# A change to a kernel

A Trainium2 kernel in Tile. Each change is traced through the code before it is run; then its result is given, and at the end why.

## The inputs

From the reference program:

~~~python
D_MODEL = 1024
BATCH = 1
SEQ = 512
DEPTH = 1
MIX_WIDTH = D_MODEL
RET_HEADS = 4
RET_DK = MIX_WIDTH // (2 * RET_HEADS)
RET_DV = MIX_WIDTH // (2 * RET_HEADS)
RET_WIDTH = RET_HEADS * RET_DV
RET_CHUNK = 128
DIFF_HEADS = 4
DIFF_DQK = MIX_WIDTH // (4 * DIFF_HEADS)
DIFF_DV = 2 * DIFF_DQK
DIFF_WIDTH = DIFF_HEADS * DIFF_DV
Q_BLOCK = 128
IN_SPLITS = [RET_HEADS * RET_DK, RET_HEADS * RET_DK, RET_WIDTH, RET_WIDTH,
             DIFF_HEADS * 2 * DIFF_DQK, DIFF_HEADS * 2 * DIFF_DQK, DIFF_WIDTH]
IN_COLS = sum(IN_SPLITS)
IN_OFFSETS = [int(o) for o in np.cumsum(IN_SPLITS)[:-1]]
PEER_HEADS = 8
PEER_TOPK = 16
N_KEYS = 128
N_EXPERTS = N_KEYS * N_KEYS
PEER_DQ = 256
PEER_TOKEN_BLOCK = 128
RMS_EPS = 1e-6
NEG_INF = -1e30
CHUNK = 64
EPS = 1e-6
N_HEADS_A = 8
N_KV_A = 2
HEAD_DIM = 64
ROT_DIM = HEAD_DIM // 4
ROPE_THETA = 500000.0
N_IDX_HEADS = 8
IDX_DIM = 32
IDX_ROT_DIM = IDX_DIM // 4
TOPK_MAX = 256
WIDTH_A = N_HEADS_A * HEAD_DIM
N_POOL_GROUPS = 4
def setup_inputs(seed=0):
    out = dict(first_inputs(seed))
    for name, value in second_inputs(seed + 1).items():
        if name != "x":
            out[name + "_2"] = value
    return out
def setup_inputs(seed=0):
    import zlib
    import numpy as np
    out = dict(_drawn_inputs(seed))
    spreads = {}
    factors = {'diff_lambda': 6.481,
     'diff_subln_g': 3.642,
     'norm_ffn_g': 3.312,
     'norm_g_2': 5.734,
     'merge_bias_2': 8.0,
     'q_norm_g_2': 8.0,
     'k_norm_g_2': 8.0}
    for name, (base, spread) in spreads.items():
        noise = np.random.default_rng([zlib.crc32(name.encode()), seed]).standard_normal(out[name].shape)
        drawn = base * np.exp(spread * noise) if base else spread * noise
        out[name] = __import__('jax').numpy.asarray(drawn.astype(out[name].dtype))
    for name, factor in factors.items():
        out[name] = (out[name] * factor).astype(out[name].dtype)
    return out
~~~

## The kernel

This version passes the check below. Parts that the changes do not touch are left out, as marked.

~~~python
from contextlib import ExitStack
import numpy as np
import concourse.bass as bass
import concourse.tile as tile
from concourse import mybir
F32 = mybir.dt.float32
F32R = mybir.dt.float32r
BF16 = mybir.dt.bfloat16
F16 = mybir.dt.float16
I32 = mybir.dt.int32
U32 = mybir.dt.uint32
AF = mybir.ActivationFunctionType
OP = mybir.AluOpType
AX = mybir.AxisListType
P = 128
D = 1024
T = 512
NT = T // P
EPS = 1e-6
NEG = -1e30
GONE = -3e38
TWO_PI = 2.0 * np.pi
LI = 0.8 - 0.6 * float(np.exp(-0.0))
def shape_constants():
    r = np.arange(P, dtype=np.float64)
    d = np.arange(T, dtype=np.float64)
    parts = {"ident": np.eye(P)}
# ... lines 28 to 34 left out
    dist = r[:, None] - (d[None, :] - (T - P))
    parts["ali"] = np.where(dist >= 0, -dist, NEG)
    parts["row"] = np.tile(np.arange(float(P)), (P, 1))
    half = r // 64
    parts["blk"] = np.where(half[None, :] <= half[:, None], 0.0, NEG)
    parts["iota"] = np.tile(np.arange(16.0), (P, 1))
    fa = np.float32(500000.0) ** (-np.arange(8, dtype=np.float32) / np.float32(8))
    fi = np.float32(500000.0) ** (-np.arange(4, dtype=np.float32) / np.float32(4))
    parts["freq"] = np.tile(np.concatenate([fa, fi]).astype(np.float32), (P, 1))
    cnt = np.stack([1.0 / np.minimum(np.arange(16) + 1, w) for w in (2, 4, 8, 16)])
    parts["icnt"] = np.tile(cnt.reshape(1, -1), (P, 1))
    at, out = {}, []
    n = 0
    for k, v in parts.items():
        v = np.asarray(v, np.float32)
        at[k] = (n, v.shape[1])
        n += v.shape[1]
        out.append(v)
    return np.ascontiguousarray(np.concatenate(out, axis=1)), at
def bcast_rows(ap, n):
    return bass.AP(tensor=ap.tensor, offset=ap.offset, ap=[[0, P], [1, n]])
class Net:
    def __init__(self, tc, ctx, a, const_at, dbg=None):
        self.tc, self.nc, self.ctx, self.a = tc, tc.nc, ctx, a
        self.dbg = dbg or {}
        self.const_at = const_at
        nc = self.nc
        pool = lambda name, bufs=1, **k: ctx.enter_context(tc.tile_pool(name=name, bufs=bufs, **k))
# ... lines 63 to 66 left out
        self.ident = self.const(self.keep, "ident")
        self.xs, self.ei, self.gw, self.s = {}, {}, {}, {}
        self.xd = [self.dram.tile([P, D], F32, name=f"xd{t}") for t in range(NT)]
        self.xnd = {t: self.dram.tile([P, D], F32, name=f"xnd{t}") for t in GATHER}
        self.half = self.keep.tile([P, 16], F32, name="half")
        nc.gpsimd.memset(self.half, -0.5)
        self.turn = 0
        self.whole = True
    def load(self, pool, ts, src):
        for t in ts:
            xt = pool.tile([P, D], F32, name=f"x{t % 3}")
            self.nc.sync.dma_start(xt, src(t))
            self.xs[t] = xt
    def const(self, pool, name):
        o, n = self.const_at[name]
        t = pool.tile([P, n], F32, name="c_" + name)
        self.nc.sync.dma_start(t, self.a["consts"][:, o:o + n])
        return t
    def row(self, pool, ap, n, name, **k):
        t = pool.tile([P, n], F32, name=name, **k)
        self.nc.sync.dma_start(t, bcast_rows(ap, n))
        return t
    def show(self, name, ap, idx=None):
        if name in self.dbg:
            o = self.a["dbg_" + name]
            self.nc.sync.dma_start(o if idx is None else o[idx], ap)
    def acc(self):
        return self.ps.tile([P, 512], F32, name="acc", bufs=4)
    def sc(self):
        return self.ps.tile([P, 512], F32, name="sc", bufs=2)
    def sa(self, i):
        return self.acc() if i % 2 else self.sc()
    def tr(self):
        return self.ps.tile([P, 4, P], F32, name="tr", bufs=2)
    def split(self, hi, lo, src, eng=None):
        self.nc.scalar.activation(hi, src, AF.Copy)
        (eng or self.nc.vector).tensor_tensor(lo, src, hi.bitcast(F32), OP.subtract)
    def rstd(self, ss, n, width):
        nc = self.nc
        ms = self.wk.tile([P, 16], F32, name="ms", bufs=3)
        nc.vector.tensor_scalar(ms[:, :n], ss, 1.0 / width, EPS, op0=OP.mult, op1=OP.add)
        r = self.wk.tile([P, 16], F32, name="rstd", bufs=3)
        nc.gpsimd.tensor_tensor(r[:, :n], ms[:, :n], self.half[:, :n], OP.pow)
        return r
    def norm(self, out, x, g, scratch=None):
        nc = self.nc
        ss = self.wk.tile([P, 1], F32, name="ss", bufs=3)
        nc.scalar.activation(out if scratch is None else scratch, x, AF.Square, accum_out=ss)
        r = self.rstd(ss, 1, D)
        nc.vector.scalar_tensor_tensor(out, x, r[:, :1], g, op0=OP.mult, op1=OP.mult)
    def tsplit(self, hl, src, k0, i, bank=None):
        nc = self.nc
        for j in range(0, src.shape[1] // P, 4):
            p = (bank or self.tr)()
            for c in range(4):
                nc.tensor.transpose(p[:, c, :], src[:, (j + c) * P:(j + c + 1) * P], self.ident)
            at = (slice(None), slice(k0 + j, k0 + j + 4), slice(i * P, (i + 1) * P))
            if len(hl) == 1:
                nc.scalar.activation(hl[0][at], p, AF.Copy)
            else:
                self.split(hl[0][at], hl[1][at], p)
    def pair(self, n):
        if n == 1 and self.whole:
            return self.tp.tile([P, 8, P], F32, name="Tall"),
        hi = self.tp.tile([P, 8, n * P], F32R, name="Thi", padded_shape=[P, 8, self.tpn * P])
        lo = self.tp.tile([P, 8, n * P], F32R, name="Tlo", padded_shape=[P, 8, self.tpn * P])
        return hi, lo
    def weights(self, w, c0, n, nk, whole=False):
        nc = self.nc
        v = lambda b: b[:, :2 * n].rearrange("p (a n) -> p a n", a=2)
        for kk in range(0, nk, 2):
            raw = v(self.ws.tile([P, D], F32, name="raw", bufs=self.nraw))
            nc.sync.dma_start(raw, w[kk * P:(kk + 2) * P, c0:c0 + n].rearrange("(a p) n -> p a n", p=P))
            parts = [raw]
            if not whole:
                parts = [v(self.ws.tile([P, D], F32R, name=x, bufs=3)) for x in ("whi", "wlo")]
                self.turn += 1
                self.split(*parts, raw, nc.gpsimd if self.turn % self.lo_of[1] < self.lo_of[0] else None)
            for i in range(2):
                yield kk + i, [x[:, i, :] for x in parts]
    @staticmethod
    def passes(x, w):
        if len(x) == 1:
            return [(x[0], w[0])]
        return [(x[0], w[0]), (x[0], w[1]), (x[1], w[0])]
    def proj(self, hl, w, c0, n, nk, ntile, evac, k0=0):
        ps = [self.acc() for _ in range(ntile)]
        for k, parts in self.weights(w, c0, n, nk, len(hl) == 1):
            for i in range(ntile):
                ws = self.passes([x[:, k0 + k, i * P:(i + 1) * P] for x in hl], parts)
                for q, (x, y) in enumerate(ws):
                    self.nc.tensor.matmul(ps[i][:, :n], x, y, start=k == 0 and q == 0,
                                          stop=k == nk - 1 and q == len(ws) - 1)
        for i in range(ntile):
            evac(i, ps[i][:, :n])
    def projT(self, hl, w, c0, ntile, dst, scales, pool):
        nc = self.nc
        ncol = ntile * P
        if ntile == 1 and len(hl) == 2:
            def evac(i, p):
                t = pool.tile([P, 512], F32, name="pjt")
                nc.scalar.activation(t, p, AF.Copy)
                q = self.tr()
                for c in range(4):
                    nc.tensor.transpose(q[:, c, :], t[:, c * P:(c + 1) * P], self.ident)
                if len(set(scales)) == 1:
                    nc.scalar.activation(dst, q, AF.Copy, scale=scales[0])
                else:
                    for c in range(4):
                        nc.scalar.activation(dst[:, c, :], q[:, c, :], AF.Copy, scale=scales[c])
            self.proj(hl, w, c0, 512, 8, 1, evac)
            return
        ps = [self.acc() for _ in range(4)]
        for k, parts in self.weights(w, c0, 512, 8, len(hl) == 1):
            for c in range(4):
                ws = self.passes([x[:, c * P:(c + 1) * P] for x in parts], [x[:, k, :] for x in hl])
                for q, (x, y) in enumerate(ws):
                    nc.tensor.matmul(ps[c][:, :ncol], x, y, start=k == 0 and q == 0, stop=k == 7 and q == len(ws) - 1)
        for c in range(4):
            nc.scalar.activation(dst[:, c, :], ps[c][:, :ncol], AF.Copy, scale=scales[c])
    def mixer_setup(self, pool):
# ... lines 188 to 190 left out
        self.rkT = pool.tile([P, 4, T], F32, name="rkT")
        self.dkT = pool.tile([P, 4, T], F32, name="dkT")
        self.rv = pool.tile([P, NT, 512], F32, name="rv")
        self.dv = pool.tile([P, NT, 512], F32, name="dv")
        gs = self.row(pool, a["diff_subln_g"], P, "g_sub")
        nc.vector.tensor_scalar(gs, gs, 1.0 - LI, None, op0=OP.mult)
        self.gs = gs
        lam = pool.tile([P, 4], F32, name="lam")
        with self.tc.tile_pool(name="lp", bufs=1) as lpp:
            lp = self.row(lpp, a["diff_lambda"], 256, "lp")
            scr = lpp.tile([P, 64], F32, name="scr")
            for i in range(2):
# ... lines 203 to 207 left out
        nc.vector.tensor_tensor(lam[:, 1:2], lam[:, 3:4], lam[:, 2:3], OP.subtract)
        nc.vector.tensor_scalar(lam[:, 1:2], lam[:, 1:2], -LI, None, op0=OP.add)
        self.lam = lam
    def mixer(self, ts):
# ... lines 212 to 214 left out
        t0 = ts[0]
        cols = slice(t0 * P, (t0 + n) * P)
        slopes = [2.0 ** (-8.0 * (h + 1) / 4) for h in range(4)]
        hl = self.pair(n)
        self.load(self.xe, ts, lambda t: self.a["x"][0, t * P:(t + 1) * P, :])
        g = self.row(self.hn, self.a["norm_mix_g"], D, "grow")
        for i, t in enumerate(ts):
            h = self.hn.tile([P, D], F32, name="h")
            self.norm(h, self.xs[t], g)
            self.tsplit(hl, h, 0, i)
        with tc.tile_pool(name="mq", bufs=1) as mq, tc.tile_pool(name="mw", bufs=2) as mw:
            dqT = mq.tile([P, 4, n * P], F32, name="dqT")
            mix = mq.tile([P, n, D], F32, name="mixed")
            def put(dst, i0=0, f=AF.Copy):
                return lambda i, p: nc.scalar.activation(dst[:, i0 + i, :], p, f)
# ... lines 230 to 233 left out
            def front(i, t, h):
                w_ = (t + 1) * P
                pe = []
                sm = mw.tile([P, 2], F32, name="sm", bufs=3)
# ... lines 238 to 247 left out
            def back(i, t, h):
                if h == 0:
                    heads[0] = mw.tile([P, 512], F32, name="heads", bufs=1)
                aT = self.transposed(mw, soft.pop((i, h)), t + 1)
                o = self.sc()
                for j in range(t + 1):
                    nc.tensor.matmul(o[:, 0:P], aT[:, j, :], self.dv[:, j, h * P:(h + 1) * P], start=j == 0, stop=j == t)
                nc.scalar.activation(heads[0][:, h * P:(h + 1) * P], o[:, 0:P], AF.Copy)
                if h == 3:
                    self.headnorm(heads[0], lambda h: self.gs, mix[:, i, 512:1024])
            self.staged([(i, t, h) for i, t in enumerate(ts) for h in range(4)], front, back)
            qT = mq.tile([P, 4, n * P], F32, name="rqT")
            sg = mq.tile([P, n, 512], F32, name="sg")
# ... lines 261 to 265 left out
            for i, t in enumerate(ts):
# ... lines 267 to 269 left out
                for h in range(4):
# ... lines 271 to 274 left out
                    pt = mw.tile([P, w_], F32, name="PT", padded_shape=[P, T])
# ... lines 276 to 282 left out
            for c in (0, 512):
                def add(i, p):
                    x = self.xs[ts[i]][:, c:c + 512]
                    nc.vector.tensor_tensor(x, p, x, OP.add)
# ... lines 287 to 289 left out
    def expo(self, pool, s, bias, n, sm, name, scale=1.0, bufs=2):
        nc = self.nc
        e = pool.tile([P, n], F32, name=name, padded_shape=[P, T], bufs=bufs)
        mx = pool.tile([P, 1], F32, name="mx", bufs=4)
        nc.vector.tensor_tensor_reduce(e, s, bias, -scale, -GONE, OP.add, OP.min, accum_out=mx)
        nc.scalar.activation(e, e, AF.Exp, bias=mx, scale=-1.0, accum_out=sm)
        return e
    def transposed(self, pool, src, n):
        nc = self.nc
        p = self.tr()
        for j in range(n):
            nc.tensor.transpose(p[:, j, :], src[:, j * P:(j + 1) * P], self.ident)
        t = pool.tile([P, n, P], F32, name="aT", padded_shape=[P, 4, P])
        nc.scalar.activation(t, p[:, :n, :], AF.Copy)
        return t
    def headnorm(self, o, scale, dst):
        nc = self.nc
        ss = self.wk.tile([P, 4], F32, name="hss", bufs=3)
        for h in range(4):
            s = slice(h * P, (h + 1) * P)
            nc.scalar.activation(dst[:, s], o[:, s], AF.Square, accum_out=ss[:, h:h + 1])
        r = self.rstd(ss, 4, P)
        for h in range(4):
            s = slice(h * P, (h + 1) * P)
            nc.vector.scalar_tensor_tensor(dst[:, s], o[:, s], r[:, h:h + 1], scale(h), op0=OP.mult, op1=OP.mult)
    def top16(self, lists):
        nc = self.nc
        for r in (slice(0, 8), slice(8, 16)):
            for v, ix, src in lists:
                nc.vector.max(v[:, r], src)
            for v, ix, src in lists:
                nc.vector.max_index(ix[:, r], v[:, r], src)
            if r.start == 0:
                for v, ix, src in lists:
                    nc.vector.match_replace(src, v[:, r], src, GONE)
    def select_setup(self, pool):
        nc = self.nc
        iota = self.const(pool, "iota")
        self.iota = self.keep.tile([P, 16], BF16, name="iotab")
        nc.vector.tensor_copy(self.iota, iota)
        self.skT = pool.tile([P, 16, P], F32, name="skT")
        with self.tc.tile_pool(name="skp", bufs=2) as skp:
            for j in range(0, 16, 4):
                sk = skp.tile([P, 4, P], F32, name="sk")
# ... lines 334 to 338 left out
    def scores(self, ts, sp, sw):
# ... lines 340 to 343 left out
        for i, t in enumerate(ts):
            xn = sw.tile([P, D], F32, name="xnt", bufs=1)
            self.norm(xn, self.xs[t], g)
            self.tsplit(hl, xn, 0, i)
            if t in GATHER:
                nc.sync.dma_start(self.xnd[t], xn)
            nc.sync.dma_start(self.xd[t], self.xs[t])
        for t in ts:
            st = sp.tile([P, 16, P], F32, name=f"s{t}", bufs=1)
            self.s[t] = st
        for b in range(4):
            qT = sw.tile([P, 4, n * P], F32, name="pqT")
            self.projT(hl, a["peer_wq"][0], b * 512, n, qT, [1.0] * 4, sw)
            for i, t in enumerate(ts):
                p = self.sc()
                for j in range(4):
                    nc.tensor.matmul(p[:, j * P:(j + 1) * P], qT[:, j, i * P:(i + 1) * P],
                                     self.skT[:, 4 * b + j, :], start=True, stop=True)
                nc.scalar.activation(self.s[t][:, 4 * b:4 * b + 4, :].rearrange("p a b -> p (a b)"), p, AF.Copy)
        return hl
    def select(self, t, sw, idx):
        nc = self.nc
        full = [P, 8, 16, 16]
        flat = lambda x: x.rearrange("p a b -> p (a b)")
        v = sw.tile([P, 8, 2, 16], F32, name="v")
        ix = sw.tile([P, 8, 2, 16], U32, name="ix")
        self.top16([(v[:, h, q, :], ix[:, h, q, :], self.s[t][:, 2 * h + q, :]) for h in range(8) for q in range(2)])
        cand = sw.tile([P, 8, 136], F32, name="cand", bufs=1)
        nc.vector.tensor_tensor(cand[:, :, 0:128].rearrange("p h (a b) -> p h a b", b=16),
                                v[:, :, 0, 0:8, None].to_broadcast([P, 8, 8, 16]),
                                v[:, :, 1, None, :].to_broadcast([P, 8, 8, 16]), OP.add)
        nc.vector.tensor_tensor(cand[:, :, 128:136], v[:, :, 0, 8:16],
                                v[:, :, 1, 0:1].to_broadcast([P, 8, 8]), OP.add)
        cv = sw.tile([P, 8, 16], F32, name="cv")
        ci = sw.tile([P, 8, 16], U32, name="ci")
        self.top16([(cv[:, h, :], ci[:, h, :], cand[:, h]) for h in range(8)])
        ixb = sw.tile([P, 8, 2, 16], BF16, name="ixb", bufs=1)
        nc.vector.tensor_copy(ixb, ix)
        cu = sw.tile([P, 3, 8, 16], U32, name="cu", bufs=1)
# ... lines 383 to 385 left out
        cf = sw.tile([P, 3, 8, 16], F32, name="cf", bufs=1)
        nc.vector.tensor_copy(cf, cu)
        ab = sw.tile([P, 2, 8, 16], BF16, name="ab", bufs=1)
        d = sw.tile([P, 8, 16], F32, name="d", bufs=1)
        nc.vector.scalar_tensor_tensor(flat(d), flat(cf[:, 2]), -120.0, flat(cf[:, 0]), op0=OP.add, op1=OP.subtract)
        nc.vector.scalar_tensor_tensor(flat(d), flat(cf[:, 2]), 127.5, flat(d), op0=OP.is_gt, op1=OP.mult)
        nc.vector.tensor_tensor(ab[:, 0], cf[:, 0], d, OP.add)
        nc.vector.scalar_tensor_tensor(flat(ab[:, 1]), flat(cf[:, 2]), 127.5, flat(cf[:, 1]), op0=OP.is_lt, op1=OP.mult)
        fnd = sw.tile([P, 3, 8, 16], F32, name="fnd", bufs=2)
        for q in range(2):
            oh = sw.tile([P, 8, 16, 16], BF16, name="oh", bufs=1)
            nc.vector.tensor_tensor(oh, ab[:, q, :, :, None].to_broadcast(full),
                                    self.iota[:, None, None, :].to_broadcast(full), OP.is_equal)
            nc.vector.tensor_tensor(oh, oh, ixb[:, :, q, None, :].to_broadcast(full), OP.mult)
            nc.vector.tensor_reduce(fnd[:, q], oh, AX.X, OP.add)
        gw = self.ga.tile([P, 8, 16], F32, name=f"gw{t}", bufs=1) if t in GATHER else fnd[:, 2]
        sm = sw.tile([P, 8], F32, name="gsm")
        f3 = [P, 8, 16]
        nc.vector.tensor_tensor(gw, cv, cv[:, :, 0:1].to_broadcast(f3), OP.subtract)
        nc.scalar.activation(gw, gw, AF.Exp)
        nc.vector.tensor_reduce(sm, gw, AX.X, OP.add)
        nc.vector.reciprocal(sm, sm)
        nc.vector.tensor_tensor(gw, gw, sm[:, :, None].to_broadcast(f3), OP.mult)
        self.show("gw", flat(gw), slice(t * P, (t + 1) * P))
        if t in GATHER:
            ei = self.ga.tile([P, P], I32, name=f"ei{t}", bufs=1)
            nc.vector.scalar_tensor_tensor(ei, flat(fnd[:, 0]), 128.0, flat(fnd[:, 1]), op0=OP.mult, op1=OP.add)
            self.ei[t], self.gw[t] = ei, flat(gw)
        else:
            p = self.wide()
            for j in range(3):
                nc.tensor.transpose(p[:, j, :], flat(fnd[:, j]), self.ident)
            o = DENSE.index(t) * P
            nc.scalar.activation(idx[:, 0:3, o:o + P], p[:, 0:3, :], AF.Copy)
            nc.scalar.activation(idx[:, 3, o:o + P], p[:, 0, :], AF.Copy, scale=-1.0)
            nc.scalar.activation(idx[:, 4, o:o + P], p[:, 2, :], AF.Copy, scale=-1.0)
    def gather(self, t, hold):
        nc, a = self.nc, self.a
        ei, gw = self.ei[t], self.gw[t]
        act = self.ga.tile([P, P], F32, name="act")
        xn = self.ga.tile([P, D], F32, name="gx", bufs=1)
        nc.sync.dma_start(xn, self.xnd[t])
        for k in range(P):
            r = self.fetch(a["peer_u"][0], ei, k, k >= hold)
            nc.vector.scalar_tensor_tensor(r, r, 1.0, xn, op0=OP.mult, op1=OP.mult, accum_out=act[:, k:k + 1])
        nc.scalar.activation(act, act, AF.Gelu)
        nc.vector.tensor_tensor(act, act, gw, OP.mult)
        x = self.ga.tile([P, D], F32, name="gx", bufs=1)
        nc.sync.dma_start(x, self.xd[t])
        for k in range(P):
            r = self.fetch(a["peer_v"][0], ei, k, P + k >= hold)
            nc.vector.scalar_tensor_tensor(x, r, act[:, k:k + 1], x, op0=OP.mult, op1=OP.add)
        nc.sync.dma_start(self.xd[t], x)
        self.show("x2", x, slice(t * P, (t + 1) * P))
    def fetch(self, src, ei, k, hold):
        r = self.ga.tile([P, D], F32, name="rows", bufs=ROWS)
        with self.tc.issue_after(self.mark) if hold else ExitStack():
            self.nc.gpsimd.indirect_dma_start(out=r, out_offset=None, in_=src,
                                              in_offset=bass.IndirectOffsetOnAxis(ap=ei[:, k:k + 1], axis=0))
        return r
    def spread(self, idx, sa, sb, gb):
        nc = self.nc
        row = self.const(gb, "row")
        for t in range(0, sa.shape[2], 4):
            p = self.acc()
            for i in range(4):
                u = t + i
                i1, i2, g, mi1, mg = (idx[:, q, u:u + 1] for q in range(5))
                B = gb.tile([P, P], F32, name="B", bufs=AB)
                A = gb.tile([P, P], F32, name="A", bufs=AB)
                (nc.gpsimd if u % BP[1] < BP[0] else nc.vector).tensor_scalar(B, row, i2, None, op0=OP.is_equal)
                if u % AA[1] < AA[0]:
                    nc.scalar.activation(A, row, AF.Abs, bias=mi1)
                    nc.scalar.activation(A, A, AF.Relu, bias=g, scale=mg)
                else:
                    nc.vector.tensor_scalar(A, row, i1, g, op0=OP.is_equal, op1=OP.mult)
                self.last = nc.tensor.matmul(p[:, i * P:(i + 1) * P], B, A, start=True, stop=True)
            g = p.rearrange("p (t a) -> p a t", t=4)
            d = sa[:, :, t:t + 4]
            nc.vector.tensor_tensor(d, d, g[:, 0:EARLY, :], OP.mult)
            nc.scalar.activation(sb[:, :, t:t + 4], g[:, EARLY:, :], AF.Copy)
            if t == HOLD:
                self.sb_last = sb[:, 0, t:t + 1]
                self.hold(gb)
    def wide(self):
        return self.ps.tile([P, 4, P], F32, name="acc", bufs=4)
    def up(self, e, hl, nt, dst, pool, half, bank=None):
# ... lines 473 to 475 left out
        u = self.st.tile([P, D], F32, name="raw", bufs=RAW)
        nc.sync.dma_start(u, self.a["peer_u"][0, e * P:(e + 1) * P, :])
        h = self.sc()
        for f in range(2):
            uh = pool.tile([P, 4, P], F32R, name="uh", bufs=half)
            ul = pool.tile([P, 4, P], F32R, name="ul", bufs=half)
# ... lines 482 to 488 left out
    def hold(self, gb):
        t = gb.tile([P, 1], F32, name="held")
        self.mark = self.nc.gpsimd.tensor_copy(t, self.sb_last).ins
    def early(self, e, hl, nt, du):
        w = du.tile([P, nt], F32, name="w", bufs=WX)
        self.up(e, hl, nt, w, du, HALF)
        return w
    def dense(self, ts, hl, sa, sb, du, dn, ahead):
        nc, a = self.nc, self.a
        n = len(ts)
        nt = n * P
        mm = nc.tensor.matmul
        slot = lambda e: sa[:, e, :] if e < EARLY else sb[:, e - EARLY, :]
        def later(e, w=None):
            nc.vector.tensor_tensor(slot(e), slot(e), w or self.early(e, hl, nt, du), OP.mult)
        V = {}
        def vp(e):
            v = self.st.tile([P, D], F32, name="raw", bufs=RAW)
            nc.sync.dma_start(v, a["peer_v"][0, e * P:(e + 1) * P, :])
            V[e] = []
            for c in range(2):
                vh = dn.tile([P, 512], F32R, name="vh", bufs=VH)
                vl = dn.tile([P, 512], F32R, name="vl", bufs=VH)
                self.split(vh, vl, v[:, c * 512:(c + 1) * 512], nc.gpsimd if e % VLO[1] < VLO[0] else None)
                V[e].append((vh, vl))
        def op(e):
            wh = dn.tile([P, nt], F32R, name="wh")
            wl = dn.tile([P, nt], F32R, name="wl")
            self.split(wh, wl, slot(e))
            for c, (vh, vl) in enumerate(V.pop(e)):
                for i in range(n):
                    s = slice(i * P, (i + 1) * P)
                    mm(o[i][c], wh[:, s], vh, start=e == 0, stop=False)
                    mm(o[i][c], wh[:, s], vl, start=False, stop=False)
                    mm(o[i][c], wl[:, s], vh, start=False, stop=e == P - 1)
        o = [[self.acc() for _ in range(2)] for _ in range(n)]
        for e, w in enumerate(ahead):
            later(EARLY + e, w)
        done = EARLY + len(ahead)
        vp(0)
        for e in range(P):
            if e + 1 < P:
                vp(e + 1)
            op(e)
            while done < P and done - EARLY - len(ahead) < (e + 1) * (P - EARLY - len(ahead)) / LASTUP:
                later(done)
                done += 1
        for i, t in enumerate(ts):
            x = self.st.tile([P, D], F32, name="raw", bufs=RAW)
            nc.sync.dma_start(x, self.xd[t])
            for c in range(2):
                h = x[:, c * 512:(c + 1) * 512]
                nc.vector.tensor_tensor(h, o[i][c], h, OP.add)
            nc.sync.dma_start(self.xd[t], x)
            self.show("x2", x, slice(t * P, (t + 1) * P))
    def rope_tables(self, pool):
        nc, a = self.nc, self.a
        pi = pool.tile([P, NT], I32, name="pi")
        nc.sync.dma_start(pi, a["positions_2"][0].rearrange("(n p) -> p n", p=P))
        freq = self.const(pool, "freq")
        pf = pool.tile([P, NT], F32, name="pf")
        nc.vector.tensor_copy(pf, pi)
        full = [P, NT, 12]
        ang = pool.tile(full, F32, name="ang")
        nc.vector.tensor_tensor(ang, pf[:, :, None].to_broadcast(full), freq[:, None, :].to_broadcast(full), OP.mult)
        k = pool.tile(full, F32, name="kk")
        magic = 1.5 * 2.0 ** 23
        nc.vector.tensor_scalar(k, ang, 1.0 / TWO_PI, magic, op0=OP.mult, op1=OP.add)
        nc.vector.tensor_scalar(k, k, -magic, None, op0=OP.add)
        c1 = 6.28125
        c2 = round((TWO_PI - c1) * 2 ** 19) / 2 ** 19
        c3 = TWO_PI - c1 - c2
        for c in (c1, c2, c3):
            nc.vector.scalar_tensor_tensor(ang, k, -c, ang, op0=OP.mult, op1=OP.add)
        lim = 3.1415925
        sin = pool.tile(full, F32, name="sin")
        cos = pool.tile(full, F32, name="cos")
        nc.vector.tensor_scalar(sin, ang, lim, -lim, op0=OP.min, op1=OP.max)
        nc.vector.tensor_scalar(cos, ang, float(np.pi / 2), None, op0=OP.add)
        nc.vector.tensor_scalar(k, cos, float(np.pi), -TWO_PI, op0=OP.is_gt, op1=OP.mult)
        nc.vector.tensor_tensor(cos, cos, k, OP.add)
        nc.vector.tensor_scalar(cos, cos, lim, -lim, op0=OP.min, op1=OP.max)
        nc.scalar.activation(sin, sin, AF.Sin)
        nc.scalar.activation(cos, cos, AF.Sin)
        return cos, sin
    def rope(self, pool, x, n, half, cos, sin):
        nc = self.nc
        f = [P, n, half]
        t1, t2 = x[:, :, 0:half], x[:, :, half:2 * half]
        c, s = cos[:, None, :].to_broadcast(f), sin[:, None, :].to_broadcast(f)
        w = pool.tile([P, 4, n, half], F32, name=f"rope{half}", bufs=1)
        nc.vector.tensor_tensor(w[:, 0], t1, c, OP.mult)
        nc.vector.tensor_tensor(w[:, 1], t2, s, OP.mult)
        nc.vector.tensor_tensor(w[:, 2], t1, s, OP.mult)
        nc.vector.tensor_tensor(w[:, 3], t2, c, OP.mult)
        nc.vector.tensor_tensor(t1, w[:, 0], w[:, 1], OP.subtract)
        nc.vector.tensor_tensor(t2, w[:, 2], w[:, 3], OP.add)
    def second_setup(self, pool):
        nc, a = self.nc, self.a
        self.cos, self.sin = self.rope_tables(pool)
        self.gains = [self.row(self.hn, a[x], D, x, bufs=1) for x in ("final_norm_g", "norm_g_2")]
        self.psc = self.row(pool, a["pool_scale_2"], 512, "psc")
        gqk = pool.tile([P, 2, 64], F32, name="gqk")
        nc.sync.dma_start(gqk[:, 0], bcast_rows(a["q_norm_g_2"], 64))
        nc.sync.dma_start(gqk[:, 1], bcast_rows(a["k_norm_g_2"], 64))
        nc.vector.tensor_scalar(gqk[:, 0], gqk[:, 0], 64 ** -0.5, None, op0=OP.mult)
        self.gqk = gqk
        self.blk = self.const(pool, "blk")
        self.icnt = self.const(pool, "icnt")
        self.pw = pool.tile([P, 4, P], F32, name="pw")
        nc.sync.dma_start(self.pw, a["pool_w_2"][0].rearrange("g c d -> c g d"))
        self.kT = pool.tile([P, T], F32, name="kT2")
        self.kiT = pool.tile([P, T], F32, name="kiT")
        self.vn = pool.tile([P, NT, P], F32, name="vn")
        self.tail = pool.tile([P, 4, 16], F32, name="tail")
        nc.gpsimd.memset(self.tail, 0.0)
    def second(self, ts, bp, bw):
        nc, a = self.nc, self.a
        w = a["w_in_2"][0]
        n = len(ts)
        t0 = ts[0]
        ncol = n * P
        hl = self.pair(n)
        g_fin, g_2 = self.gains
        for i, t in enumerate(ts):
            x = self.hn.tile([P, D], F32, name="x2", bufs=1)
            nc.sync.dma_start(x, self.xd[t])
            h = self.hn.tile([P, D], F32, name="h2", bufs=1)
            self.norm(x, x, g_fin, scratch=h)
            nc.sync.dma_start(self.xd[t], x)
            self.show("xf", x, slice(t * P, (t + 1) * P))
            self.norm(h, x, g_2)
            self.tsplit(hl, h, 0, i)
        wide = 16 + ncol
        qk = bp.tile([P, n, 640], F32, name="qk", padded_shape=[P, GN, 640])
        qi = bp.tile([P, n, 296], F32, name="qi", padded_shape=[P, GN, 296])
        za = bp.tile([P, n, 512], F32, name="za", padded_shape=[P, GN, 512])
        zb = bp.tile([P, n, 512], F32, name="zb", padded_shape=[P, GN, 512])
        uT = bp.tile([P, 4, wide], F32, name="uT", padded_shape=[P, 4, 16 + GN * P])
        G = bp.tile([P, n, 2 * D], F32, name="G", padded_shape=[P, GN, 2 * D])
        def put_q(i, p):
            nc.scalar.activation(qk[:, i, 0:512], p, AF.Copy)
        def put_kv(i, p):
            nc.scalar.activation(qk[:, i, 512:640], p[:, 0:128], AF.Copy)
            nc.vector.tensor_copy(self.vn[:, ts[i], :], p[:, 128:256])
            nc.vector.tensor_copy(qi[:, i, 0:20], p[:, 256:276])
        def put_qi(i, p):
            nc.scalar.activation(qi[:, i, 20:296], p, AF.Copy)
# ... lines 637 to 639 left out
        qT = bp.tile([P, 4, ncol], F32, name="qT2", padded_shape=[P, 4, GN * P])
        qiT = bp.tile([P, 2, ncol], F32, name="qiT", padded_shape=[P, 2, GN * P])
        for i, t in enumerate(ts):
            x = qk[:, i, :].rearrange("p (h d) -> p h d", d=64)
            sq = bw.tile([P, 10, 64], F32, name="qsq", bufs=1)
            nc.vector.tensor_tensor(sq, x, x, OP.mult)
            ss = bw.tile([P, 10], F32, name="qss")
            nc.vector.tensor_reduce(ss, sq, AX.X, OP.add)
            r = self.rstd(ss, 10, 64)
            nc.vector.tensor_tensor(x, x, r[:, :10, None].to_broadcast([P, 10, 64]), OP.mult)
            nc.vector.tensor_tensor(x[:, 0:8], x[:, 0:8], self.gqk[:, 0, None, :].to_broadcast([P, 8, 64]), OP.mult)
            nc.vector.tensor_tensor(x[:, 8:10], x[:, 8:10], self.gqk[:, 1, None, :].to_broadcast([P, 2, 64]), OP.mult)
            self.rope(bw, x, 10, 8, self.cos[:, t, 0:8], self.sin[:, t, 0:8])
            y = qi[:, i, 0:288].rearrange("p (h d) -> p h d", d=32)
            self.rope(bw, y, 9, 4, self.cos[:, t, 8:12], self.sin[:, t, 8:12])
            nc.vector.tensor_scalar(qi[:, i, 288:296], qi[:, i, 288:296], 1.0 / 16, None, op0=OP.mult)
            xr = bw.tile([P, 4, 2, 64], F32, name="xr", bufs=1)
            nc.gpsimd.tensor_copy(xr, x[:, 0:8].rearrange("p (g c) d -> p c g d", g=2))
            kr = bw.tile([P, 4, 32], F32, name="kr", bufs=1)
# ... lines 659 to 671 left out
        av = qk[:, :, 0:512]
        self.attend(ts, qT, qiT, qi, av, bw)
        def put_za(i, p):
            nc.scalar.activation(za[:, i, :], p, AF.Silu)
        def put_zb(i, p):
            nc.scalar.activation(zb[:, i, :], p, AF.Silu)
            nc.gpsimd.tensor_tensor(zb[:, i, :], zb[:, i, :], self.psc, OP.mult)
        self.proj(hl, w, 1064, 512, 8, n, put_za)
        nc.vector.tensor_copy(uT[:, :, 0:16], self.tail)
        self.projT(hl, w, 1576, n, uT[:, :, 16:], [1.0] * 4, bw)
        nc.vector.tensor_copy(self.tail, uT[:, :, ncol:])
        self.proj(hl, w, 2088, 512, 8, n, put_zb)
        for b in range(4):
            mb = self.row(bw, a["merge_bias_2"][0, b // 2, (b % 2) * 512:], 512, "mb", bufs=1)
            def put_g(i, p):
                d = G[:, i, b * 512:(b + 1) * 512]
                nc.vector.tensor_tensor(d, p, mb, OP.add)
                nc.scalar.activation(d, d, AF.Sigmoid)
            self.proj(hl, w, 2600 + b * 512, 512, 8, n, put_g)
        hl = self.pair(n)
        for i, t in enumerate(ts):
            nc.vector.tensor_tensor(av[:, i, :], av[:, i, :], za[:, i, :], OP.mult)
            self.show("a2", av[:, i, :], slice(t * P, (t + 1) * P))
            self.tsplit(hl, av[:, i, :], 0, i)
        pl = self.pooled(uT, t0, ncol, bw)
        for i, t in enumerate(ts):
            p = self.sc()
            for c in range(4):
                nc.tensor.matmul(p[:, c * P:(c + 1) * P], pl[:, c, i * P:(i + 1) * P], self.pw[:, c, :], start=True, stop=True)
            bv = bw.tile([P, 512], F32, name="bv", bufs=1)
            nc.vector.tensor_tensor(bv, p, zb[:, i, :], OP.mult)
            self.show("b2", bv, slice(t * P, (t + 1) * P))
            self.tsplit(hl, bv, 4, i)
        for c in (0, 512):
            def put_a(i, p):
                d = G[:, i, c:c + 512]
                nc.vector.tensor_tensor(d, p, d, OP.mult)
            def put_b(i, p):
                d, o = G[:, i, D + c:D + c + 512], G[:, i, c:c + 512]
                nc.vector.tensor_tensor(d, p, d, OP.mult)
                nc.vector.tensor_tensor(o, o, d, OP.add)
# ... lines 713 to 717 left out
        for c in (0, 512):
            def put_o(i, p):
                o = bw.tile([P, 512], F32, name="o", bufs=OB)
                nc.sync.dma_start(o, self.xd[ts[i]][:, c:c + 512])
                nc.vector.tensor_tensor(o, p, o, OP.add)
                nc.sync.dma_start(a["out"][0, ts[i] * P:(ts[i] + 1) * P, c:c + 512], o)
            self.proj(hl, a["w_out_2"][0], c, 512, 8, n, put_o)
    @staticmethod
    def staged(steps, front, back):
        for k in range(len(steps) + 1):
            if k < len(steps):
                front(*steps[k])
            if k:
                back(*steps[k - 1])
    def index(self, t, i, qiT, wi, pool):
        nc = self.nc
        n = (t + 1) * P
        if t == 0:
            return self.blk
        isc = pool.tile([P, n], F32, name="isc", padded_shape=[P, T])
        for h in range(8):
            r = slice(32 * (h % 4), 32 * (h % 4) + 32)
            s = self.sc()
            nc.tensor.matmul(s[:, :n], qiT[r, h // 4, i * P:(i + 1) * P], self.kiT[r, :n], start=True, stop=True)
            rl = pool.tile([P, n], F32, name="rl", padded_shape=[P, T])
# ... lines 743 to 745 left out
            else:
                nc.vector.scalar_tensor_tensor(isc, rl, wi[:, h:h + 1], isc, op0=OP.mult, op1=OP.add)
        nc.vector.tensor_tensor(isc[:, n - P:n], isc[:, n - P:n], self.blk, OP.add)
        for _ in range(16):
            m8 = pool.tile([P, 8], F32, name="m8")
            nc.vector.max(m8, isc)
            nc.vector.match_replace(isc, m8, isc, GONE)
        nc.vector.tensor_scalar(isc, isc, GONE / 2, NEG, op0=OP.is_gt, op1=OP.mult)
        return isc
    def attend(self, ts, qT, qiT, qi, av, pool):
        nc = self.nc
        bm = {t: self.index(t, i, qiT, qi[:, i, 288:296], pool) for i, t in enumerate(ts)}
        sums, soft = {}, {}
        def front(i, t, h):
            n = (t + 1) * P
            if h == 0:
                sums[i] = pool.tile([P, 8], F32, name="asm")
            r = slice(64 * (h // 4), 64 * (h // 4) + 64)
            s = self.sc()
            nc.tensor.matmul(s[:, :n], qT[r, h % 4, i * P:(i + 1) * P], self.kT[r, :n], start=True, stop=True)
            sm = sums[i][:, h:h + 1]
            soft[i, h] = self.expo(pool, s[:, :n], bm[t][:, :n], n, sm, "pe")
            nc.vector.reciprocal(sm, sm)
        def back(i, t, h):
            eT = self.transposed(pool, soft.pop((i, h)), t + 1)
            o = self.sc()
            for j in range(t + 1):
                nc.tensor.matmul(o[:, 0:64], eT[:, j, :], self.vn[:, j, 64 * (h // 4):64 * (h // 4) + 64],
                                 start=j == 0, stop=j == t)
            nc.scalar.activation(av[:, i, h * 64:(h + 1) * 64], o[:, 0:64], AF.Copy, scale=sums[i][:, h:h + 1])
        self.staged([(i, t, h) for i, t in enumerate(ts) for h in range(8)], front, back)
    def pooled(self, uT, t0, ncol, pool):
        nc = self.nc
        wide = 16 + ncol
        for c in range(4):
# ... lines 781 to 783 left out
            for step in range(c + 1):
                sh = 1 << step
                nx = pool.tile([P, wide], F32, name="psum_", padded_shape=[P, 16 + GN * P])
                lead += sh
                nc.vector.tensor_tensor(nx[:, lead:], cur[:, lead:], cur[:, lead - sh:wide - sh], OP.add)
                cur = nx
            if t0 == 0:
                f = pool.tile([P, 16], F32, name="pfirst")
# ... lines 792 to 794 left out
            if t0 == 0:
                nc.vector.tensor_copy(u[:, 16:32], f)
        return uT[:, :, 16:]
ROWS = 3
RAW = 3
HALF = 2
HALFE = 6
WX = 7
VH = 3
EARLY = 48
LASTUP = 120
VLO = (1, 1)
LO1 = (0, 1)
LO2 = (0, 1)
LO3 = (2, 3)
HOLD = 240
HOLDS = [256, 0]
AA = (1, 2)
BP = (1, 2)
AB = 8
DENSE = [1, 2]
GATHER = [0, 3]
WHOLE = True
OB = 1
GROUPS = [[0, 1, 2], [3]]
GN = max(len(g) for g in GROUPS)
def build(tc, a, const_at, dbg=None, parts=("mixer", "peer", "second")):
    with ExitStack() as ctx:
        n = Net(tc, ctx, a, const_at, dbg)
        pool = lambda name, bufs=1, **k: tc.tile_pool(name=name, bufs=bufs, **k)
        n.ga = ctx.enter_context(pool("ga", 2, side="right"))
        first(n, parts, pool)
        if "second" in parts:
            n.tpn, n.nraw, n.whole = GN, 3, WHOLE
            with pool("tp2") as n.tp, pool("hn2", 2) as n.hn, pool("ws2") as n.ws, pool("b2") as b2, \
                    pool("bp") as bp, pool("bw", 2) as bw:
                n.lo_of = LO3
                n.second_setup(b2)
                for ts in GROUPS:
                    n.second(ts, bp, bw)
def first(n, parts, pool):
    n.tpn, n.nraw = 3, 4
    nd = len(DENSE) * P
    with ExitStack() as right:
        with pool("xe") as n.xe, pool("tp1") as n.tp, pool("ws1") as n.ws, pool("sk") as sk:
            with pool("b1") as b1, pool("hn") as n.hn:
                n.mixer_setup(b1)
                n.lo_of = LO1
                n.mixer([0])
                n.select_setup(sk)
                with pool("sp") as sp, pool("se", 2) as se:
                    with pool("sw", 2) as sw:
                        n.scores([0], sp, sw)
                    n.select(0, se, None)
                n.lo_of = LO2
                n.mixer([1, 2, 3])
            hd = right.enter_context(pool("hd", side="right"))
            dh = [hd.tile([P, 8, nd], F32R, name=f"dh{i}") for i in range(2)]
            n.st = right.enter_context(pool("st", side="right"))
            picks = right.enter_context(ExitStack())
            idx = picks.enter_context(pool("idx", side="right")).tile([P, 5, nd], F32, name="idx")
            keys = ExitStack()
            late = keys.enter_context(pool("late", side="right"))
            se = keys.enter_context(pool("se", side="right"))
            with pool("sw", 2) as sw:
                hl = n.scores([1, 2, 3], late, sw)
            for d, h in zip(dh, hl):
                n.nc.gpsimd.tensor_copy(d, h[:, :, 0:nd])
        with pool("sa") as sap:
            sa = sap.tile([P, EARLY, nd], F32, name="sa")
            with pool("ue") as ue:
                for e in range(EARLY):
                    n.up(e, dh, nd, sa[:, e, :], ue, HALFE, n.wide if e % 2 else None)
                for t in DENSE + [3]:
                    n.select(t, se, idx)
            keys.close()
            with pool("sb") as sbp:
                sb = sbp.tile([P, P - EARLY, nd], F32, name="sb")
                with pool("du") as du:
                    with pool("gb", 2) as gb:
                        ahead = [n.early(EARLY + i, dh, nd, du) for i in range(WX)]
                        n.spread(idx, sa, sb, gb)
                    picks.close()
                    with pool("dn", 2) as dn:
                        n.dense(DENSE, dh, sa, sb, du, dn, ahead)
        for t, hold in zip(GATHER, HOLDS):
            n.gather(t, hold)
_INS = ["x", "norm_mix_g", "w_in", "diff_lambda", "diff_subln_g", "w_out", "norm_ffn_g", "peer_wq", "peer_subkeys",
        "peer_u", "peer_v", "final_norm_g", "positions_2", "norm_g_2", "w_in_2", "merge_bias_2", "q_norm_g_2",
        "k_norm_g_2", "pool_w_2", "pool_scale_2", "w_branch_a_2", "w_branch_b_2", "w_out_2"]
def kernel(**inputs):
    import concourse.bacc as _bacc
    from concourse.bass_utils import run_bass_kernel_spmd as _run
    nc = _bacc.Bacc("TRN2", target_bir_lowering=False, num_devices=1)
    consts, const_at = shape_constants()
    arrays, a = {}, {}
    for name in _INS:
        v = np.ascontiguousarray(inputs[name])
        arrays["in_" + name] = v
        a[name] = nc.dram_tensor("in_" + name, v.shape, mybir.dt.from_np(v.dtype), kind="ExternalInput").ap()
    arrays["consts"] = consts
    a["consts"] = nc.dram_tensor("consts", consts.shape, F32, kind="ExternalInput").ap()
    a["out"] = nc.dram_tensor("out", (1, T, D), F32, kind="ExternalOutput").ap()
    with tile.TileContext(nc, schedule_with_timeline_sim=True) as tc:
        build(tc, a, const_at)
    r = _run(nc, [arrays], core_ids=[0])
    return r.results[0]["out"]
~~~

## The check

Each version is built for the chip and then run in the instruction-level simulator with its race detector on. The run must end, and the outputs must be finite and agree with the reference within bounds. A version can fail by a data race, a semaphore race, a deadlock, NaN or inf, wrong values, a read of memory that it has not written, or a refusal by the build. The simulator fills memory that was never written with NaN and refuses most reads of bytes that still belong to an earlier tile. Tile gives a tile its slot at its first write; tiles of one tag take their slots in the order in which the code first writes them, while other ready work may be reordered; a deadlock over slots is found when the kernel is built.

## Change 1, to the kernel above

~~~diff
--- before.py
+++ after.py
@@ -127,7 +127,7 @@
                 self.split(hl[0][at], hl[1][at], p)
     def pair(self, n):
         if n == 1 and self.whole:
-            return self.tp.tile([P, 8, P], F32, name="Tall"),
+            return self.tp.tile([P, 8, P], F32, name="Thi", padded_shape=[P, 8, self.tpn * P]),
         hi = self.tp.tile([P, 8, n * P], F32R, name="Thi", padded_shape=[P, 8, self.tpn * P])
         lo = self.tp.tile([P, 8, n * P], F32R, name="Tlo", padded_shape=[P, 8, self.tpn * P])
         return hi, lo
@@ -436,7 +436,6 @@
             r = self.fetch(a["peer_v"][0], ei, k, P + k >= hold)
             nc.vector.scalar_tensor_tensor(x, r, act[:, k:k + 1], x, op0=OP.mult, op1=OP.add)
         nc.sync.dma_start(self.xd[t], x)
-        self.show("x2", x, slice(t * P, (t + 1) * P))
     def fetch(self, src, ei, k, hold):
         r = self.ga.tile([P, D], F32, name="rows", bufs=ROWS)
         with self.tc.issue_after(self.mark) if hold else ExitStack():
@@ -533,14 +532,16 @@
             while done < P and done - EARLY - len(ahead) < (e + 1) * (P - EARLY - len(ahead)) / LASTUP:
                 later(done)
                 done += 1
-        for i, t in enumerate(ts):
-            x = self.st.tile([P, D], F32, name="raw", bufs=RAW)
-            nc.sync.dma_start(x, self.xd[t])
-            for c in range(2):
-                h = x[:, c * 512:(c + 1) * 512]
-                nc.vector.tensor_tensor(h, o[i][c], h, OP.add)
-            nc.sync.dma_start(self.xd[t], x)
-            self.show("x2", x, slice(t * P, (t + 1) * P))
+        self.sums = dict(zip(ts, o))
+    def after(self, t):
+        nc = self.nc
+        x = self.hn.tile([P, D], F32, name="x2")
+        nc.sync.dma_start(x, self.xd[t])
+        for c, o in enumerate(self.sums.pop(t, ())):
+            h = x[:, c * 512:(c + 1) * 512]
+            nc.vector.tensor_tensor(h, o, h, OP.add)
+        self.show("x2", x, slice(t * P, (t + 1) * P))
+        return x
     def rope_tables(self, pool):
         nc, a = self.nc, self.a
         pi = pool.tile([P, NT], I32, name="pi")
@@ -586,7 +587,7 @@
     def second_setup(self, pool):
         nc, a = self.nc, self.a
         self.cos, self.sin = self.rope_tables(pool)
-        self.gains = [self.row(self.hn, a[x], D, x, bufs=1) for x in ("final_norm_g", "norm_g_2")]
+        self.gains = [self.row(pool, a[x], D, x, bufs=1) for x in ("final_norm_g", "norm_g_2")]
         self.psc = self.row(pool, a["pool_scale_2"], 512, "psc")
         gqk = pool.tile([P, 2, 64], F32, name="gqk")
         nc.sync.dma_start(gqk[:, 0], bcast_rows(a["q_norm_g_2"], 64))
@@ -611,8 +612,7 @@
         hl = self.pair(n)
         g_fin, g_2 = self.gains
         for i, t in enumerate(ts):
-            x = self.hn.tile([P, D], F32, name="x2", bufs=1)
-            nc.sync.dma_start(x, self.xd[t])
+            x = self.after(t)
             h = self.hn.tile([P, D], F32, name="h2", bufs=1)
             self.norm(x, x, g_fin, scratch=h)
             nc.sync.dma_start(self.xd[t], x)
@@ -818,21 +818,21 @@
 OB = 1
 GROUPS = [[0, 1, 2], [3]]
 GN = max(len(g) for g in GROUPS)
-def build(tc, a, const_at, dbg=None, parts=("mixer", "peer", "second")):
+def build(tc, a, const_at, dbg=None):
     with ExitStack() as ctx:
         n = Net(tc, ctx, a, const_at, dbg)
         pool = lambda name, bufs=1, **k: tc.tile_pool(name=name, bufs=bufs, **k)
         n.ga = ctx.enter_context(pool("ga", 2, side="right"))
-        first(n, parts, pool)
-        if "second" in parts:
-            n.tpn, n.nraw, n.whole = GN, 3, WHOLE
-            with pool("tp2") as n.tp, pool("hn2", 2) as n.hn, pool("ws2") as n.ws, pool("b2") as b2, \
-                    pool("bp") as bp, pool("bw", 2) as bw:
-                n.lo_of = LO3
-                n.second_setup(b2)
-                for ts in GROUPS:
-                    n.second(ts, bp, bw)
-def first(n, parts, pool):
+        first(n, pool)
+        n.tpn, n.nraw, n.whole, n.lo_of = GN, 3, WHOLE, LO3
+        with pool("tp2") as n.tp, pool("hn2", 2) as n.hn, pool("ws2") as n.ws, pool("b2") as b2, \
+                pool("bp") as bp, pool("bw", 2) as bw:
+            for t, hold in zip(GATHER, HOLDS):
+                n.gather(t, hold)
+            n.second_setup(b2)
+            for ts in GROUPS:
+                n.second(ts, bp, bw)
+def first(n, pool):
     n.tpn, n.nraw = 3, 4
     nd = len(DENSE) * P
     with ExitStack() as right:
@@ -877,8 +877,6 @@
                     picks.close()
                     with pool("dn", 2) as dn:
                         n.dense(DENSE, dh, sa, sb, du, dn, ahead)
-        for t, hold in zip(GATHER, HOLDS):
-            n.gather(t, hold)
 _INS = ["x", "norm_mix_g", "w_in", "diff_lambda", "diff_subln_g", "w_out", "norm_ffn_g", "peer_wq", "peer_subkeys",
         "peer_u", "peer_v", "final_norm_g", "positions_2", "norm_g_2", "w_in_2", "merge_bias_2", "q_norm_g_2",
         "k_norm_g_2", "pool_w_2", "pool_scale_2", "w_branch_a_2", "w_branch_b_2", "w_out_2"]
~~~

### Trace

1. The diff in order.
 - `pair`: the one-tile case moves from tag `Tall` to tag `Thi`, F32, padded to [P, 8, tpn*P].
 - `gather`: a debug `show` goes away.
 - `dense`: the closing loop (load `xd`, add the four accumulators, store) becomes `self.sums = dict(zip(ts, o))`. A new `after(t)` does the load and add in an `x2` tile of `self.hn`.
 - `second_setup`: the gains move from `hn2` to pool `b2`.
 - `second`: `x = self.after(t)` replaces the `x2` tile with `bufs=1` and its load.
 - `build` and `first`: `parts` goes away, and the gathers move inside the second phase's pools, before `second_setup`.

2. Names and calls. `kernel` calls `build(tc, a, const_at)`, and `first(n, pool)` matches its definition. The printed body of `first` never reads `parts`. `self.sums` is set in `dense`, before `second` reads it, and `sums` in `attend` is a local dict. `after` uses `self.hn`, which is `hn2` by then. `row(pool, a[x], D, x, bufs=1)` matches the signature. `n.tpn`, `n.nraw` and `n.whole` are now set before the gathers, which read none of them.

3. Contents of `sums`. `ts` is [1, 2] and `o` is a list of two lists of two `acc` tiles, giving {1: [o00, o01], 2: [o10, o11]}. `after(0)` and `after(3)` pop `()` and only load. `after(1)` adds o00 to columns 0..511 and o01 to 512..1023, and `after(2)` does the same with its pair. The removed loop had the same pairing. Each tile is popped once, so nothing is added twice.

4. Could the four held accumulators block PSUM? `acc` has `bufs=4` and all four slots now stay live until `after(1)` and `after(2)`.
 - Between `dense` and `after(2)` come `gather(0)`, `gather(3)`, `second_setup`, then in `second` the calls `pair`, `after(0)`, `norm` and `tsplit(hl, h, 0, 0)`, then t=1 and t=2.
 - The gathers use SBUF and DMA only. `second_setup` has a memset, loads, vector work and two `Sin` activations, with no PSUM tile.
 - `tsplit` has `bank=None`, so it takes `self.tr()`, tag `tr` with two slots of its own.
 - The first new `acc` writer is a `proj` after the loop over `ts`. Its slots free when the adds of `after(1)` and `after(2)` end, and those adds need nothing from `proj`.
 There is no cycle. Group [3] starts with `sums` empty.

5. Does anything overwrite a bank before it is read? The last write into each is `stop=e == P - 1` at e=127. Later `acc` tiles must wait for a release that depends on the vector adds. The skill's PSUM page demands that a TensorE writer and a VectorE reader of one bank be kept apart by waits. The adds depend on the matmuls through the tile, and the banks belong to one tile each. `tensor_tensor(h, o, h)` has one PSUM input and one SBUF input, which respects that page's limit of one PSUM tensor input for VectorE. The pools `dn`, `du` and `sb` close earlier, but they held only the matmuls' operands, whose release follows those matmuls.
 The creation of pool `ps` lies in the omitted lines of `__init__`. `sc`, `tr` and `acc` already draw on it in both phases.

6. DRAM order on `xd`.
 - t=1 and t=2: `scores` stores `self.xs[t]` to `xd[t]`. Formerly the sum was stored there and reloaded. Now `after` loads the original, adds, and `second` normalises and stores it. `put_o` reads that later version. No other printed reader needs the intermediate sum.
 - t=0 and t=3: `gather` ends with `dma_start(self.xd[t], x)`, and `after(t)` loads from the same DRAM tile, traced later. That is a tracked read after write.
 - The store of normalised `x` follows the load on the same tile, and `x` depends on that load.

7. Slots of `x2`. It now inherits 2 from `hn2`. x(0) takes slot 0, x(1) slot 1, and x(2) waits for x(0) to finish its store and its second `norm`. None of those touch x(2) or PSUM `acc`. x(0) depends on `gather(0)`, which depends only on `xnd[0]`, `xd[0]`, `ei` and `gw`, all produced in `first`. `h2` keeps one slot; h(1)'s Square comes after the transposes of h(0), in code order. This closes without a cycle.

8. The gathers' new place. `self.ga` was opened in `ctx`, outside everything, so its tiles still exist. `gather(0, 256)` never holds, since the largest P + k is 255. `gather(3, 0)` holds on every fetch, with an edge to `self.mark`, a gpsimd copy traced at t == HOLD = 240 in `spread`; `sa.shape[2]` is 256, so t=240 occurs. The mark lies earlier in trace and waits on nothing from a gather. `rows` cycles through 3 slots, each read by the vector instruction just after its fetch. The two `gx` uses share one slot, and the second is written after all 128 reads of the first.

9. The `Thi` tag. Could a reader of an older tile come after the next tile's first write?
 - Phase one: `mixer([0])`, then the pair for `scores([0])`, then `mixer([1, 2, 3])`. The hl returned for [0] is discarded, so its last reads precede the next pair.
 - Phase two: group [0, 1, 2] takes pair 1, replaced by the second `self.pair(n)` after the last `merge` projection. Group [3] repeats this with F32 tiles. Rebinding happens after the last printed use of the old one.
 - Widths: tile [P, 8, 128] in a slot of 8*384*4 = 12288 bytes. Accesses are `x[:, k0 + k, i*P:(i+1)*P]` with i=0, `x[:, k, :]`, and the write slice 0..127. All are in bounds, and every one of the 8 blocks is written by `tsplit` (0..7 from 1024 columns, or 0..3 and 4..7).
 - Types: the tile is F32 and meets raw F32 weights when `len(hl) == 1`, so F32R is not mixed in.
 The pair lines inside `mixer` and `scores` are partly left out; nothing printed separates n=1 from n=3 there.

10. Space for phase two, per partition. `Tall` gone: 8*128*4 = 4096 bytes less. `x2` second slot: 1024*4 = 4096 bytes more. Gains: 8192 bytes leave `hn2` and 8192 enter `b2`. The net is 0 bytes. Phase one loses 4096 bytes in `tp1` and gains none.

11. First reads of moved data. The gains are loaded in `second_setup`, traced before `second`. All of `x2` is filled by its 1024-column load before the two 512-column adds. `norm` with `scratch=h` writes `h` by Square before anything reads it. Nothing unwritten is reached.

12. Weighing. The riskiest new access is the vector read of the four `acc` tiles long after `dense`. It is closed by `p = (bank or self.tr)()` with no bank passed, which keeps every transpose between `dense` and `after(2)` off tag `acc`. The shared `Thi` slot comes second and closes on code order, apart from the unseen lines. Space nets to zero. The forecast is that the version builds, runs and agrees with the reference.

Verdict before the run: it passes the check (chance of passing: 90 in 100).

### Result

The version passed the check.

## Why change 1 passed

A near version deadlocked:

~~~text
DeadlockException: Deadlock detected!
Tile x2_17581 (needed by I-17582, InstDMACopy from kernel.py::620) is waiting for a slot of tag 'x2' (without tag= or offset=, a tile's tag is its name) of pool 'hn2' (bufs=2); all of that tag's slots are held by x2_17571, x2_17575.
Tile mb_19138 (needed by I-19139, InstDMACopy from kernel.py::87) is waiting for a slot of tag 'mb' (without tag= or offset=, a tile's tag is its name) of pool 'bw' (bufs=1); all of that tag's slots are held by mb_19031.
[cut]
~~~

From that version to this one (the hunks that bear on the fault; 3 others are left out):

~~~diff
--- before.py
+++ after.py
@@ -534,15 +533,14 @@
                 later(done)
                 done += 1
-        return o
-    def finish(self, ts, o):
-        nc = self.nc
-        for i, t in enumerate(ts):
-            x = self.hn.tile([P, D], F32, name="x2")
-            nc.sync.dma_start(x, self.xd[t])
-            for c in range(2):
-                h = x[:, c * 512:(c + 1) * 512]
-                nc.vector.tensor_tensor(h, o[i][c], h, OP.add)
-            self.show("x2", x, slice(t * P, (t + 1) * P))
-            self.xs[t] = x
+        self.sums = dict(zip(ts, o))
+    def after(self, t):
+        nc = self.nc
+        x = self.hn.tile([P, D], F32, name="x2")
+        nc.sync.dma_start(x, self.xd[t])
+        for c, o in enumerate(self.sums.pop(t, ())):
+            h = x[:, c * 512:(c + 1) * 512]
+            nc.vector.tensor_tensor(h, o, h, OP.add)
+        self.show("x2", x, slice(t * P, (t + 1) * P))
+        return x
     def rope_tables(self, pool):
         nc, a = self.nc, self.a
@@ -615,8 +613,5 @@
         g_fin, g_2 = self.gains
         for i, t in enumerate(ts):
-            x = self.xs.pop(t, None)
-            if x is None:
-                x = self.hn.tile([P, D], F32, name="x2")
-                nc.sync.dma_start(x, self.xd[t])
+            x = self.after(t)
             h = self.hn.tile([P, D], F32, name="h2", bufs=1)
             self.norm(x, x, g_fin, scratch=h)
@@ -836,5 +831,4 @@
                 n.gather(t, hold)
             n.second_setup(b2)
-            n.finish(DENSE, o)
             for ts in GROUPS:
                 n.second(ts, bp, bw)
~~~

The easiest place to break is tag `x2` of `hn2`, which has two slots. `x = self.after(t)` stands inside `for i, t in enumerate(ts)`, so x2 tiles are first written in the order 0, 1, 2 and each is consumed in its own trip. x(2) waits for x(0), whose loads, norms and store need no later x2 tile.

The near version called `n.finish(DENSE, o)` before the group loop. Tiles for t=1 and t=2 took both slots, then t=0 asked for a third. Line 620 of the message is, by the hunk's line numbers, the load under `if x is None`, so `self.xs` held no entry there; the lines that emptied it of the tiles from `load` are not printed. The message names `x2_17581`, needed by a DMA copy, with both slots held by `x2_17571` and `x2_17575`; these are likely t=0 against t=1 and t=2. The holders are last used in trips 1 and 2. Those trips need the single `h2` slot after h(0), and h(0) needs x(0). The `mb` line is likely a follow-on.

The rule is Tile's slot rule in the stated check (same-tag tiles first written in code order), with the message's slot count. The four `acc` sums also stay held, two until the adds of `after(1)` and two until those of `after(2)`; the printed lines before them draw transposes from `tr`, so they make no cycle.

On a chip. No chip run of this version is shown, and a pass in the simulator leaves that open.

The trace in hindsight. The forecast was right. Step 7 decided it: it ordered x(0), x(1), x(2) and found that x(0)'s release needs no later tile, the property the near version lost. Step 12 ranked the `acc` reads as riskiest, while the near run broke on `x2`.

Step 5 is false in "they held only the matmuls' operands": `du` also held the `w` tiles that `later` multiplies by, and `sb` held slots that `self.split(wh, wl, slot(e))` reads; the accumulating matmuls' operands sat in `dn`.

Steps 5 and 9 leaned on left-out lines of `__init__`, `mixer`, `scores` and `second`. The pass settles, for the simulator, the doubts over the `Thi` sharing and the space.

To carry over. When a load that takes a slot is moved ahead of the loop that consumes it, list that tag's tiles in first-write order and check that, with `bufs` of them held, at least one of them can be released without a later one.
